# A change to a kernel

A Trainium2 kernel in raw Bass. Each change is traced through the code before it is run; then its result is given, and at the end why.

## The inputs

From the reference program:

~~~python
D_MODEL = 2048
BATCH = 1
SEQ = 512
DEPTH = 1
HEAD_DIM = 128
N_Q_HEADS = 8
N_KV_HEADS = 2
GQA_GROUP = N_Q_HEADS // N_KV_HEADS
ATTN_WIDTH = N_Q_HEADS * HEAD_DIM
KV_WIDTH = N_KV_HEADS * HEAD_DIM
WINDOW = 128
BLOCK = 128
N_BUCKETS = 32
MAX_DISTANCE = 128
HY_WIDTH = D_MODEL - ATTN_WIDTH
HY_ORDER = 2
SHORT_CONV = 3
POS_BANDS = 16
POS_EMB = 1 + 2 * POS_BANDS
FILTER_HIDDEN = 64
FAST_DECAY_PCT = 0.3
SLOW_DECAY_PCT = 1.5
DECAY_TARGET = 1e-2
MIX_WIDTH = ATTN_WIDTH + HY_WIDTH
IN_COLS = ATTN_WIDTH + 2 * KV_WIDTH + (HY_ORDER + 1) * HY_WIDTH
NORM_GROUP = 128
N_KEYS = 128
N_EXPERTS = N_KEYS * N_KEYS
PEER_HEADS = 8
PEER_QDIM = 256
PEER_QHALF = PEER_QDIM // 2
PEER_TOPK = 16
PEER_CHUNK = 128
NEG = -1e30
kernel_name = "hymba_swa_hyena_peer_deepnorm"
_drawn_inputs = setup_inputs
def setup_inputs(seed: int = 0) -> dict:
    key = jax.random.key(seed)
    ks = iter(jax.random.split(key, 40))
    beta = (8.0 * DEPTH) ** (-0.25)
    def nrm(shape, scale):
        return jax.random.normal(next(ks), shape, jnp.float32) * scale
    L = DEPTH
    return {
        "x": nrm((BATCH, SEQ, D_MODEL), 1.0),
        "ln0_g": 1.0 + nrm((D_MODEL,), 0.02),
        "ln0_b": nrm((D_MODEL,), 0.02),
        "rel_bias": nrm((N_BUCKETS, N_Q_HEADS), 0.5),
        "w_in": nrm((L, D_MODEL, IN_COLS), D_MODEL ** -0.5),
        "sink": nrm((L, N_Q_HEADS), 0.5),
        "conv_w": nrm((L, SHORT_CONV, (HY_ORDER + 1) * HY_WIDTH), 0.6),
        "conv_b": nrm((L, (HY_ORDER + 1) * HY_WIDTH), 0.02),
        "f_w1": nrm((L, POS_EMB, FILTER_HIDDEN), POS_EMB ** -0.5),
        "f_b1": nrm((L, FILTER_HIDDEN), 0.1),
        "f_freq1": 1.0 + nrm((L, FILTER_HIDDEN), 0.1),
        "f_w2": nrm((L, FILTER_HIDDEN, FILTER_HIDDEN), FILTER_HIDDEN ** -0.5),
        "f_b2": nrm((L, FILTER_HIDDEN), 0.1),
        "f_freq2": 1.0 + nrm((L, FILTER_HIDDEN), 0.1),
        "f_w3": nrm((L, FILTER_HIDDEN, HY_ORDER * 2 * HY_WIDTH), FILTER_HIDDEN ** -0.5),
        "hy_bias": nrm((L, HY_ORDER, HY_WIDTH), 0.1),
        "mix_norm_g": 1.0 + nrm((L, MIX_WIDTH), 0.02),
        "w_out": nrm((L, MIX_WIDTH, D_MODEL), beta * MIX_WIDTH ** -0.5),
        "ln1_g": 1.0 + nrm((L, D_MODEL), 0.02),
        "ln1_b": nrm((L, D_MODEL), 0.02),
        "peer_wq": nrm((L, D_MODEL, PEER_HEADS * PEER_QDIM), D_MODEL ** -0.5),
        "peer_subkeys": nrm((L, 2, N_KEYS, PEER_QHALF), PEER_QHALF ** -0.5),
        "peer_u": nrm((L, N_EXPERTS, D_MODEL), D_MODEL ** -0.5),
        "peer_v": nrm((L, N_EXPERTS, D_MODEL), beta),
        "ln2_g": 1.0 + nrm((L, D_MODEL), 0.02),
        "ln2_b": nrm((L, D_MODEL), 0.02),
    }
def setup_inputs(seed=0):
    import zlib
    import numpy as np
    out = dict(_drawn_inputs(seed))
    spreads = {}
    factors = {'sink': 64.0, 'ln2_g': 8.071, 'ln2_b': 7.757}
    for name, (base, spread) in spreads.items():
        noise = np.random.default_rng([zlib.crc32(name.encode()), seed]).standard_normal(out[name].shape)
        drawn = base * np.exp(spread * noise) if base else spread * noise
        out[name] = __import__('jax').numpy.asarray(drawn.astype(out[name].dtype))
    for name, factor in factors.items():
        out[name] = (out[name] * factor).astype(out[name].dtype)
    return out
~~~

## The kernel

This version passes the check below. Parts that the changes do not touch are left out, as marked.

~~~python
import math
from contextlib import ExitStack
import numpy as np
import concourse.bass as bass
from concourse import mybir
F32 = mybir.dt.float32
F32R = mybir.dt.float32r
U32 = mybir.dt.uint32
ALU = mybir.AluOpType
ACT = mybir.ActivationFunctionType
AX_X = mybir.AxisListType.X
P = 128
D = 2048
T = 512
KC = D // P
TT = T // P
# ... lines 17 to 21 left out
FB = 2 * T // P
PH, TOPK, NKEYS = 8, 16, 128
PAIRS = PH * TOPK
HALF = 1024
WB = 2 * HALF
# ... lines 27 to 32 stand in the diff
LOWEST = -3.0e38
TWO_PI_HI = 6.28125
TWO_PI_LO = 2.0 * math.pi - TWO_PI_HI
ROUND_MAGIC = 12582912.0
PI_BELOW = 3.1415925
class Scope(ExitStack):
    def __init__(self, nc, at, prefix=""):
        super().__init__()
        self.prefix = prefix
        self.nc, self.at, self.base = nc, at, -(-nc.sbuf_base // 64) * 64
    def sb(self, name, shape, dt=F32):
        tile = self.nc.alloc_sbuf_tensor_at(self.prefix + name, shape, dt, offset=self.base + self.at)
        self.at += -(-4 * math.prod(shape[1:]) // 64) * 64
        assert self.base + self.at <= self.nc.sbuf_usable_end, name
        return tile
    def ps(self, name, shape):
        return self.enter_context(self.nc.psum_tensor(self.prefix + name, shape, F32))
    def sem(self, name):
        sem = self.enter_context(self.nc.semaphore(self.prefix + name))
        self.callback(self.nc.sync.sem_clear, sem)
        return sem
def load_first_pieces(sp, raw, raw_landed, weights):
    for i in range(RAW):
        sp.dma_start(raw[:, i, :], weights[i // 2, :, i % 2, :]).then_inc(raw_landed[i], 16)
def split_product(pe, out, pairs, first, last):
    n = 3 * len(pairs)
    i = 0
    for s_hi, s_lo, m_hi, m_lo in pairs:
        for a, b in ((s_hi, m_hi), (s_hi, m_lo), (s_lo, m_hi)):
            mm = pe.matmul(out, a, b, start=first and i == 0, stop=last and i == n - 1)
            i += 1
    return mm
def norm_stage(nc, at, name, X, gain, bias, x_landed=None, split=None, ident=None, store=None, stored=None,
               alpha_after=False, ahead=None):
    with Scope(nc, at) as s:
# ... lines 68 to 84 left out
        hi_ready = s.sem(f"{name}_hi_ready")
        lo_ready = s.sem(f"{name}_lo_ready")
        block = s.enter_context(nc.Block())
        @block.sync
        def _(sp):
# ... lines 90 to 93 left out
            if store is not None:
                for t in range(TT):
                    sp.wait_ge(y_ready, t + 1)
                    sp.dma_start(store[t * P:(t + 1) * P, :], X[:, t, :]).then_inc(stored, 16)
        @block.vector
        def _(dve):
# ... lines 100 to 105 left out
            def statistics(t):
# ... lines 107 to 112 left out
                dve.tensor_scalar(minus_mean[:, t:t + 1], mv[:, t, 0:1], -1.0, None, ALU.mult).then_inc(var_ready, 1)
            def normalise(t):
# ... lines 115 to 120 left out
                dve.tensor_tensor(X[:, t, :], X[:, t, :], bb[:, :], ALU.add).then_inc(y_ready, 1)
            def low_parts(t):
                for q in range(4):
                    dve.wait_ge(hi_ready, 4 * t + q + 1)
                    hi = split[0][:, 4 * q:4 * q + 4, t * P:(t + 1) * P].bitcast(F32)
                    dve.tensor_tensor(split[1][:, 4 * q:4 * q + 4, t * P:(t + 1) * P],
                                      turned[:, q, :].rearrange("p (k t) -> p k t", k=4), hi,
                                      ALU.subtract).then_inc(lo_ready, 1)
# ... lines 129 to 167 left out
def projection_stage(nc, at, name, raw, raw_landed, place_free, weights, n_blocks, x_hi, x_lo, out):
    with Scope(nc, at) as s:
        w_hi = s.sb(f"{name}_w_hi", [P, 2, WB], F32R)
        w_lo = s.sb(f"{name}_w_lo", [P, 2, WB], F32R)
        acc = s.ps(f"{name}_acc", [P, 2, 512])
        hi_ready = s.sem(f"{name}_hi_ready")
        lo_ready = s.sem(f"{name}_lo_ready")
        block_done = s.sem(f"{name}_block_done")
# ... lines 176 to 179 left out
        def _(sp):
            def load(g, i):
                sp.dma_start(raw[:, i % RAW, :], weights[g * 4 + i // 2, :, i % 2, :]).then_inc(raw_landed[i % RAW], 16)
# ... lines 183 to 190 left out
        def _(act):
            def high(g, j):
                for i in (2 * j, 2 * j + 1):
                    act.wait_ge(raw_landed[i % RAW], g * 32 + 16 * (i // RAW + 1))
                    act.activation(w_hi[:, j % 2, (i % 2) * HALF:(i % 2 + 1) * HALF], raw[:, i % RAW, :],
                                   ACT.Copy).then_inc(hi_ready, 1)
            def steps(g, nexts):
                for j in range(4):
                    act.wait_ge(block_done, g * 4 + (j + 1))
                    act.activation(out[:, g * 4 + j, :], acc[:, j % 2, :], ACT.Copy).then_inc(bank_free, 1)
                    if j + 2 < nexts:
                        high(g, j + 2)
# ... lines 203 to 210 left out
        def _(dve):
            with dve.Fori(0, n_groups) as g:
                for i in range(8):
                    dve.wait_ge(hi_ready, g * 8 + (i + 1))
                    at = (i // 2) % 2, slice((i % 2) * HALF, (i % 2 + 1) * HALF)
# ... lines 216 to 218 left out
        def _(pe):
            with pe.Fori(0, n_groups) as g:
                for j in range(4):
                    pe.wait_ge(lo_ready, g * 8 + (2 * j + 2))
                    pe.wait_ge(bank_free, g * 4 + (j + 1))
                    pairs = [(w_hi[:, j % 2, k * P:(k + 1) * P], w_lo[:, j % 2, k * P:(k + 1) * P],
                              x_hi[:, k, :], x_lo[:, k, :]) for k in range(KC)]
                    split_product(pe, acc[:, j % 2, :], pairs, True, True).then_inc(block_done, 1)
def opening_stage(nc, at, x_landed, a, X0, ident, ones, hidden, bias):
    with Scope(nc, at) as s:
# ... lines 229 to 239 left out
        acc = s.ps("filter_acc", [P, 2, 512])
# ... lines 241 to 309 left out
def attention_stage(nc, at, low_at, proj, mixT, ident, bias, sink, v_tok, x1_tok, taps_dram, tap_bias_dram):
    first = NQ + 2 * NKV
    with Scope(nc, at) as s, Scope(nc, low_at) as s2:
# ... lines 313 to 333 left out
        scored = s.sem("scored")
        scores_read = s.sem("scores_read")
        max_ready = s.sem("max_ready")
        exps = s.sem("exps_ready")
# ... lines 338 to 351 left out
        PLACE = [(0, 0), (1, 0), (2, 0), (0, 256)]
# ... lines 353 to 412 left out
        def _(dve):
# ... lines 414 to 434 left out
            for i in range(NQ + 1):
                if i < NQ:
                    b = i % 2
                    dve.wait_ge(scored, i + 1)
                    for n in range(TT):
                        keys = slice(*KEYS[n])
                        last = dve.scalar_tensor_tensor(sc[:, b, n, keys], scores(n), SCALE, bias[:, i, keys],
# ... lines 442 to 469 left out
            def keep(j):
                if 0 <= j < 2 * HC:
                    act.wait_ge(conv_turned, j + 1)
                    dst = v_tok if j < HC else x1_tok
                    c = (j % HC) * P
                    act.activation(dst[:, :, c:c + P], conv_ps[:, :].rearrange("p (t c) -> p t c", t=TT),
                                   ACT.Copy).then_inc(kept, 1)
# ... lines 477 to 503 left out
def long_conv_stage(nc, at, o, proj, z_tok, x1_tok, mixT, hidden, idft, dft_dram, idft_dram, decay_dram, w3_dram,
                    hy_bias_dram, ones):
    first = NQ + 2 * NKV
    with Scope(nc, at, f"order{o}_") as s:
# ... lines 508 to 518 left out
        acc = s.ps("conv_acc", [P, 4, 512])
# ... lines 520 to 619 left out
        def _(dve):
# ... lines 621 to 643 left out
            for i in range(8):
# ... lines 645 to 653 left out
                last = dve.tensor_tensor(work[:, 1, :], ui, kr, ALU.mult)
                if j == 0:
# ... lines 656 to 658 left out
                    last = dve.tensor_tensor(work[0:1, 1, :], usp[0:1, 4, cols(c)], nyq[0:1, c, :], ALU.mult)
# ... lines 660 to 677 left out
        def _(act):
            for i, (t, d, c) in enumerate(JOBS):
# ... lines 680 to 682 left out
                src = taps_f if d == 0 else taps_b
# ... lines 684 to 687 left out
def group_norm_stage(nc, at, mixT, mix_hi, mix_lo, gain_dram, group_rows_dram, group_cols_dram, ahead):
    with Scope(nc, at) as s:
# ... lines 690 to 705 left out
        high = s.sem("mix_hi_ready")
# ... lines 707 to 739 left out
        def _(dve):
# ... lines 741 to 748 left out
            for i in range(KC + 2):
                if i < KC:
                    dve.wait_ge(spread, i + 1)
                    dve.tensor_tensor(scaled[:, i, :], scaled[:, i, :], back[:, i % 4, :], ALU.mult).then_inc(normed, 1)
                if i >= 2:
                    dve.wait_ge(high, i - 1)
                    dve.tensor_tensor(mix_lo[:, i - 2, :], scaled[:, i - 2, :], mix_hi[:, i - 2, :].bitcast(F32),
                                      ALU.subtract)
def output_stage(nc, at, raw, raw_landed, X, x_dram, weights, mix_hi, mix_lo):
    with Scope(nc, at) as s:
        w_hi = s.sb("wo_hi", [P, 2, WB], F32R)
        w_lo = s.sb("wo_lo", [P, 2, WB], F32R)
        acc = s.ps("wo_acc", [P, 8, 512])
        x_landed = s.sem("wo_x_landed")
        hi_ready = s.sem("wo_hi_ready")
        lo_ready = s.sem("wo_lo_ready")
        block_done = s.sem("wo_block_done")
# ... lines 766 to 769 left out
        def _(sp):
            def load(g, i):
                sp.dma_start(raw[:, i % RAW, :], weights[g * 4 + i // 2, :, i % 2, :]).then_inc(raw_landed[i % RAW], 16)
            with sp.Fori(0, SLICES - 1) as g:
                for i in range(8):
                    sp.wait_ge(lo_ready, g * 8 + (i + 1))
                    load(g, i + RAW)
            for i in range(8 - RAW):
                sp.wait_ge(lo_ready, (SLICES - 1) * 8 + i + 1)
                load(SLICES - 1, i + RAW)
        @block.scalar
        def _(act):
            def high(g, j):
                for i in (2 * j, 2 * j + 1):
                    act.wait_ge(raw_landed[i % RAW], g * 32 + 16 * (i // RAW + 1))
                    act.activation(w_hi[:, j % 2, (i % 2) * HALF:(i % 2 + 1) * HALF], raw[:, i % RAW, :],
                                   ACT.Copy).then_inc(hi_ready, 1)
            def steps(g, nexts):
                for j in range(4):
                    if j + 2 < nexts:
                        act.wait_ge(block_done, g * 4 + (j + 1))
                        high(g, j + 2)
            act.dma_start(X[:, :, :], x_dram.rearrange("(t p) d -> p t d", p=P)).then_inc(x_landed, 16)
# ... lines 793 to 797 left out
        def add(dve, g):
            dve.wait_ge(x_landed, 16)
            dve.wait_ge(block_done, 4 * g + 4)
            for t in range(TT):
                x = X[:, t, g * 512:(g + 1) * 512]
                dve.scalar_tensor_tensor(x, x, ALPHA, acc[:, (g % 2) * 4 + t, :], ALU.mult,
                                         ALU.add).then_inc(bank_free, 1)
        @block.vector
        def _(dve):
            def low(g, i):
                dve.wait_ge(hi_ready, g * 8 + (i + 1))
                at = (i // 2) % 2, slice((i % 2) * HALF, (i % 2 + 1) * HALF)
                dve.tensor_tensor(w_lo[:, at[0], at[1]], raw[:, i % RAW, :], w_hi[:, at[0], at[1]].bitcast(F32),
                                  ALU.subtract).then_inc(lo_ready, 1)
            for i in range(4):
                low(0, i)
            for g in range(SLICES):
# ... lines 815 to 818 left out
                if g + 1 == SLICES:
                    add(dve, g)
        @block.tensor
        def _(pe):
            for g in range(SLICES):
                for j in range(4):
                    pe.wait_ge(lo_ready, g * 8 + 2 * j + 2)
                    for t in range(TT):
                        if j == 0 and g >= 2:
                            pe.wait_ge(bank_free, 4 * (g - 2) + t + 1)
                        rows = slice(t * P, (t + 1) * P)
                        pairs = [(mix_hi[:, 4 * j + k, rows], mix_lo[:, 4 * j + k, rows],
                                  w_hi[:, j % 2, k * 512:(k + 1) * 512], w_lo[:, j % 2, k * 512:(k + 1) * 512])
# ... lines 832 to 851 stand in the diff
        picks = s.sb("picks", [P, 3, TT, PAIRS])
        total = s.sb("softmax_total", [P, PH, TT])
        acc = s.ps("wq_acc", [P, 2, 512])
        key_acc = s.ps("key_acc", [P, 2, 512])
        turn_acc = s.ps("pick_turns", [P, 3, 512])
        hi_ready = s.sem("wq_hi_ready")
        lo_ready = s.sem("wq_lo_ready")
        block_done = s.sem("wq_block_done")
        q_ready = s.sem("query_ready")
        landed = s.sem("subkeys_landed")
        scored = s.sem("keys_scored")
        kept = s.sem("scores_kept")
        ranked = s.sem("keys_ranked")
# ... lines 865 to 874 stand in the diff
            def load(g, i):
                sp.dma_start(raw[:, i % RAW, :], weights[g * 4 + i // 2, :, i % 2, :]).then_inc(raw_landed[i % RAW], 16)
            sp.dma_start(keysT[:, :, :], subkeys.rearrange("s d k -> d s k")).then_inc(landed, 16)
            sp.dma_start(iota16[:, :], iotas[:, 0:TOPK]).then_inc(landed, 16)
            with sp.Fori(0, N - 1) as g:
# ... lines 880 to 890 stand in the diff
                pe.wait_ge(kept, g * 4 + (j + 1))
                for t in range(TT):
                    mm = pe.matmul(key_acc[:, j % 2, t * P:(t + 1) * P], q[:, j, t * P:(t + 1) * P],
                                   keysT[:, j % 2, :], start=True, stop=True)
                mm.then_inc(scored, 1)
            with pe.Fori(0, N) as g:
# ... lines 897 to 908 stand in the diff
                    mm = pe.transpose(turn_acc[:, x, t * P:(t + 1) * P], picks[:, x, t, :], ident[:, :])
                mm.then_inc(turned, 1)
        @block.scalar
        def _(act):
            def high(g, j):
                for i in (2 * j, 2 * j + 1):
# ... lines 915 to 944 stand in the diff
                for i in range(8):
                    pool.wait_ge(hi_ready, g * 8 + (i + 1))
# ... lines 947 to 952 stand in the diff
            def link(ins):
                links[0] += 1
                ins.then_inc(chain, 1)
                dve.wait_ge(chain, links[0])
            def top16(values, out_v, out_i):
                for t in range(TT):
                    last = dve.max(out_v(t)[:, 0:8], values(t))
                link(last)
                for t in range(TT):
                    dve.max_index(out_i(t)[:, 0:8], out_v(t)[:, 0:8], values(t))
                for t in range(TT):
                    last = dve.match_replace(values(t), out_v(t)[:, 0:8], values(t), LOWEST)
                link(last)
                for t in range(TT):
                    last = dve.max(out_v(t)[:, 8:16], values(t))
                link(last)
                for t in range(TT):
                    last = dve.max_index(out_i(t)[:, 8:16], out_v(t)[:, 8:16], values(t))
# ... lines 971 to 979 stand in the diff
                    last = dve.tensor_tensor(cand[:, t, :].rearrange("p (a b) -> p a b", a=TOPK),
                                             best[:, t, 2 * h, :].unsqueeze(2).to_broadcast([P, TOPK, TOPK]),
                                             best[:, t, 2 * h + 1, :].unsqueeze(1).to_broadcast([P, TOPK, TOPK]),
                                             ALU.add)
                link(last)
                link(top16(lambda t: cand[:, t, :], lambda t: top[:, h, t, :], lambda t: top_i[:, h, t, :]))
                dve.tensor_scalar(part_i[:, 0, :, :], top_i[:, h, :, :], 4, None, ALU.logical_shift_right)
                dve.tensor_scalar(part_i[:, 1, :, :], top_i[:, h, :, :], 15, None, ALU.bitwise_and)
                link(dve.tensor_copy(total[:, h, :], top[:, h, :, 0]))
                dve.tensor_copy(part_f[:, :, :, :], part_i[:, :, :, :])
                dve.tensor_tensor(top[:, h, :, :], top[:, h, :, :],
                                  total[:, h, :].unsqueeze(2).to_broadcast([P, TT, TOPK]),
                                  ALU.subtract).then_inc(shifted, 1)
                dve.wait_ge(shifted, h + 1)
                for side in range(2):
                    link(dve.tensor_tensor(same[:, :, :, :], part_f[:, side, :, :].unsqueeze(3).to_broadcast([P, TT, TOPK, TOPK]),
                                           iota16[:, :].unsqueeze(1).unsqueeze(1).to_broadcast([P, TT, TOPK, TOPK]),
                                           ALU.is_equal))
                    link(dve.tensor_tensor(same[:, :, :, :], same[:, :, :, :],
# ... lines 999 to 1005 stand in the diff
                if b % 2 == 1:
                    pick(b // 2)
            dve.wait_ge(exps, PH)
            link(dve.tensor_reduce(total[:, :, :], top[:, :, :, :], AX_X, ALU.add))
            link(dve.reciprocal(total[:, :, :], total[:, :, :]))
            for h in range(PH):
                last = dve.tensor_tensor(picks[:, 2, :, h * TOPK:(h + 1) * TOPK], top[:, h, :, :],
                                         total[:, h, :].unsqueeze(2).to_broadcast([P, TT, TOPK]), ALU.mult)
            last.then_inc(picked, 1)
            for x, dst in enumerate((i1T, i2T, gT)):
                dve.wait_ge(turned, x + 1)
                dve.tensor_copy(dst[:, :], turn_acc[:, x, :])
def gate_stage(nc, at, i1T, i2T, gT, iotas, g_dram, stored, ahead):
    with Scope(nc, at) as s:
        SLOTS = 4
        iota = s.sb("iota128", [P, NKEYS])
        cols = s.sb("pick_cols", [P, 3, GT])
        hot = s.sb("onehots", [P, SLOTS, 2, 4, NKEYS])
        G = s.sb("gate_tile", [P, 2, NKEYS, GT])
        acc = s.ps("gate_acc", [P, 4, 4, NKEYS])
# ... lines 1026 to 1036 left out
        def _(sp):
            sp.dma_start(iota[:, :], iotas).then_inc(landed, 16)
            load_first_pieces(sp, *ahead)
            with sp.Fori(0, TILES // 2) as g:
                for b in range(2):
                    sp.wait_ge(bank_kept, g * (2 * BANKS) + ((b + 1) * BANKS + 4))
                    sp.dma_start(g_dram[g * 2 + b], G[:, b, :, :].rearrange("p a b -> p (a b)")).then_inc(stored[b], 16)
        @block.vector
        def _(dve):
            dve.wait_ge(landed, 16)
            with dve.Fori(0, TILES) as g:
                dve.wait_ge(fourth_ready, g * (BANKS // 4) + 1)
                dve.wait_ge(weighted, g * (3 * BANKS // 4) + 1)
                for x, src in enumerate((i1T, i2T, gT)):
                    dve.tensor_copy(cols[:, x, :], src[:, bass.ds(g * GT, GT)]).then_inc(cols_ready, 1)
# ... lines 1052 to 1067 left out
        def _(pe):
            pe.sem_inc(used, SLOTS)
# ... lines 1070 to 1081 left out
        def _(act):
            def weight(g, b, m):
# ... lines 1084 to 1086 left out
                for i in range(4):
                    part = hot[:, m % SLOTS, 1, i, :]
                    ins = act.activation(part, part, ACT.Copy, scale=cols[:, 2, 4 * m + i:4 * m + i + 1])
                ins.then_inc(weighted, 1)
            act.sem_inc(fourth_ready, 1)
            act.sem_inc(weighted, 1)
            act.sem_inc(bank_kept, 4)
            for b in range(2):
                act.sem_inc(stored[b], 16)
            with act.Fori(0, TILES // 2) as g:
                for b in range(2):
                    weight(g, b, 0)
                    act.wait_ge(stored[b], g * 16 + 16)
                    for m in range(BANKS):
                        if m + 1 < BANKS:
                            weight(g, b, m + 1)
# ... lines 1103 to 1109 stand in the diff
        G = s.sb("peer_gates", [P, 2, T // GT, 2 * GT])
        act_f = s.sb("peer_gated", [P, 2, T])
        act_hi = s.sb("peer_gated_hi", [P, GC, T], F32R)
        act_lo = s.sb("peer_gated_lo", [P, GC, T], F32R)
# ... lines 1114 to 1119 stand in the diff
        gelu_ready = s.sem("peer_gelu_ready")
        gated = s.sem("peer_gated_ready")
        gated_hi = s.sem("peer_gated_hi_ready")
        gated_lo = s.sem("peer_gated_lo_ready")
# ... lines 1124 to 1165 stand in the diff
                    act.activation(pre[:, j % 2, :], pre[:, j % 2, :], ACT.Gelu).then_inc(gelu_ready, 1)
# ... lines 1167 to 1245 stand in the diff
    with Scope(nc, 0) as s:
        ident = s.sb("ident", [P, P])
        ones = s.sb("ones", [P, P])
        x_hi = s.sb("h0T_hi", [P, KC, T], F32R)
        x_lo = s.sb("h0T_lo", [P, KC, T], F32R)
        proj = s.sb("proj", [P, IN_BLOCKS, T])
    with Scope(nc, 101 * KB) as s:
        X0 = s.sb("h0", [P, TT, D])
    with Scope(nc, 177 * KB) as s:
        bias = s.sb("bias", [P, NQ, 384])
    with Scope(nc, 189 * KB) as s:
        raw = s.sb("raw_weights", [P, RAW, HALF])
        hidden = s.sb("filter_hidden", [NFILT, T])
    with Scope(nc, 0, "w_in_") as s:
        raw_landed = [s.sem(f"landed{i}") for i in range(RAW)]
# ... lines 1261 to 1279 left out
    with Scope(nc, 1 * KB) as s:
        X = s.sb("residual", [P, TT, D])
        h_hi = s.sb("h1T_hi", [P, KC, T], F32R)
        h_lo = s.sb("h1T_lo", [P, KC, T], F32R)
        i1T = s.sb("i1T", [P, T])
        i2T = s.sb("i2T", [P, T])
        gT = s.sb("gT", [P, T])
    with Scope(nc, 0, "w_out_") as s:
        raw_landed = [s.sem(f"landed{i}") for i in range(RAW)]
        group_norm_stage(nc, W_AT, mixT, mix_hi, mix_lo, a["mix_g"], a["group_rows"], a["group_cols"],
                         ahead=(raw, raw_landed, a["w_out"]))
        output_stage(nc, W_AT, raw, raw_landed, X, a["h0_dram"], a["w_out"], mix_hi, mix_lo)
    with Scope(nc, 0, "peer_wq_") as s:
# ... lines 1293 to 1306 stand in the diff
        with nc.Block() as block:
            @block.sync
            def _(sp):
                sp.wait_ge(out_stored, 16 * TT)
def t5_bucket(rel):
# ... lines 1312 to 1316 left out
def constants():
    c = {"ident": np.eye(P), "ones": np.ones((P, P)), "iota": np.tile(np.arange(P), (P, 1))}
# ... lines 1319 to 1346 left out
def layouts(i):
# ... lines 1348 to 1353 left out
    a = {
# ... lines 1355 to 1365 left out
        "peer_v": by_slices(i["peer_v"][0]).reshape(-1, P, 2, HALF),
# ... lines 1367 to 1369 left out
def kernel(**inputs):
    import concourse.bacc as bacc
    from concourse.bass_utils import run_bass_kernel_spmd
    arrays = layouts({k: np.asarray(v) for k, v in inputs.items()})
    arrays.update(constants())
    nc = bacc.Bacc("TRN2", target_bir_lowering=False, num_devices=1)
    a = {k: nc.dram_tensor(k, v.shape, mybir.dt.from_np(v.dtype), kind="ExternalInput").ap() for k, v in arrays.items()}
# ... lines 1377 to 1382 stand in the diff
    return result.results[0]["out"].reshape(1, T, D)
~~~

## The check

Each version is built for the chip and then run in the instruction-level simulator with its race detector on. The run must end, and the outputs must be finite and agree with the reference within bounds. A version can fail by a data race, a semaphore race, a deadlock, NaN or inf, wrong values, a read of memory that it has not written, or a refusal by the build. The simulator fills memory that was never written with NaN and refuses most reads of bytes that still belong to an earlier tile.

## Change 1, to the kernel above

~~~diff
--- before.py
+++ after.py
@@ -27,6 +27,7 @@
 RAW = 4
 GROUPS = 32
 GC = 4
+AHEAD = 2
 GT = 64
 ALPHA = 2.0 ** 0.25
 NEG = -1e30
@@ -832,20 +833,22 @@
                                  for k in range(4)]
                         mm = split_product(pe, acc[:, (g % 2) * 4 + t, :], pairs, j == 0, j == 3)
                     mm.then_inc(block_done, 1)
-def routing_stage(nc, at, raw, raw_landed, weights, x_hi, x_lo, subkeys, iotas, ident, i1T, i2T, gT):
-    with Scope(nc, at) as s:
+def routing_stage(nc, at, high_at, raw, raw_landed, weights, x_hi, x_lo, subkeys, iotas, ident, i1T, i2T, gT, u_dram,
+                  pre_dram):
+    with Scope(nc, at) as s, Scope(nc, high_at) as s2:
+        PLACES = 8
         w_hi = s.sb("wq_hi", [P, 2, WB], F32R)
         w_lo = s.sb("wq_lo", [P, 2, WB], F32R)
         q = s.sb("queries", [P, 4, T])
         keysT = s.sb("subkeysT", [P, 2, NKEYS])
         iota16 = s.sb("iota16", [P, TOPK])
-        S = s.sb("key_scores", [P, 4, TT, NKEYS])
+        S = s.sb("key_scores", [P, PLACES, TT, NKEYS])
         best = s.sb("best", [P, TT, 2 * PH, TOPK])
         best_i = s.sb("best_i", [P, TT, 2 * PH, TOPK], U32)
         best_f = s.sb("best_f", [P, TT, 2 * PH, TOPK])
         cand = s.sb("candidates", [P, TT, TOPK * TOPK])
         top = s.sb("top", [P, PH, TT, TOPK])
-        top_i = s.sb("top_i", [P, PH, TT, TOPK], U32)
+        top_i = s2.sb("top_i", [P, PH, TT, TOPK], U32)
         part_i = s.sb("part_i", [P, 2, TT, TOPK], U32)
         part_f = s.sb("part_f", [P, 2, TT, TOPK])
         same = s.sb("same", [P, TT, TOPK, TOPK])
@@ -865,10 +868,12 @@
         chain = s.sem("routing_chain")
         shifted = s.sem("softmax_arg_ready")
         exps = s.sem("softmax_exp_ready")
+        ahead_stored = [s.sem(f"ahead_stored{i}") for i in range(4)]
         picked = s.sem("picks_ready")
         turned = s.sem("picks_turned")
         BLOCKS = 2 * PH
         N = BLOCKS // 4
+        CHUNKS = AHEAD * GC
         block = s.enter_context(nc.Block())
         @block.sync
         def _(sp):
@@ -880,11 +885,19 @@
                 for i in range(8):
                     sp.wait_ge(lo_ready, g * 8 + (i + 1))
                     load(g, i + RAW)
-            for i in range(8 - RAW):
-                sp.wait_ge(lo_ready, (N - 1) * 8 + i + 1)
-                load(N - 1, i + RAW)
+            for i in range(8 * (N - 1) + RAW, 8 * N + 2 * CHUNKS):
+                sp.wait_ge(lo_ready, i - RAW + 1)
+                if i < 8 * N:
+                    load(N - 1, i - 8 * (N - 1))
+                else:
+                    c = i - 8 * N
+                    sp.dma_start(raw[:, i % RAW, :], u_dram[c // 2, :, c % 2, :]).then_inc(raw_landed[i % RAW], 16)
         @block.tensor
         def _(pe):
+            def project(j):
+                pairs = [(w_hi[:, j % 2, k * P:(k + 1) * P], w_lo[:, j % 2, k * P:(k + 1) * P],
+                          x_hi[:, k, :], x_lo[:, k, :]) for k in range(KC)]
+                split_product(pe, acc[:, j % 2, :], pairs, True, True).then_inc(block_done, 1)
             def scores(g, j):
                 pe.wait_ge(landed, 32)
                 pe.wait_ge(q_ready, g * 4 + (j + 1 + 2))
@@ -897,12 +910,14 @@
                 for j in range(4):
                     pe.wait_ge(lo_ready, g * 8 + (2 * j + 2))
                     pe.wait_ge(q_ready, g * 4 + (j + 1))
-                    pairs = [(w_hi[:, j % 2, k * P:(k + 1) * P], w_lo[:, j % 2, k * P:(k + 1) * P],
-                              x_hi[:, k, :], x_lo[:, k, :]) for k in range(KC)]
-                    split_product(pe, acc[:, j % 2, :], pairs, True, True).then_inc(block_done, 1)
+                    project(j)
                     if j >= 1:
                         scores(g, j - 1)
                 scores(g, 3)
+            for c in range(CHUNKS):
+                pe.wait_ge(lo_ready, 2 * (BLOCKS + c) + 2)
+                pe.wait_ge(q_ready, BLOCKS + c + 1)
+                project(c)
             pe.wait_ge(picked, 1)
             for x in range(3):
                 for t in range(TT):
@@ -915,30 +930,42 @@
                     act.wait_ge(raw_landed[i % RAW], g * 32 + 16 * (i // RAW + 1))
                     act.activation(w_hi[:, j % 2, (i % 2) * HALF:(i % 2 + 1) * HALF], raw[:, i % RAW, :],
                                    ACT.Copy).then_inc(hi_ready, 1)
-            def keep(g, j):
+            def keep(g, j, place):
                 act.wait_ge(scored, g * 4 + (j + 1))
                 act.wait_ge(ranked, g * 4 + (j + 1))
-                act.activation(S[:, j, :, :], key_acc[:, j % 2, :].rearrange("p (t k) -> p t k", t=TT),
+                act.activation(S[:, place + j, :, :], key_acc[:, j % 2, :].rearrange("p (t k) -> p t k", t=TT),
                                ACT.Copy).then_inc(kept, 1)
-            def steps(g, nexts):
+            def steps(g, place):
                 for j in range(4):
                     act.wait_ge(block_done, g * 4 + (j + 1))
                     act.activation(q[:, j, :], acc[:, j % 2, :], ACT.Copy).then_inc(q_ready, 1)
-                    if j + 2 < nexts:
-                        high(g, j + 2)
+                    high(g, j + 2)
                     if j >= 1:
-                        keep(g, j - 1)
-                keep(g, 3)
+                        keep(g, j - 1, place)
+                keep(g, 3, place)
             act.sem_inc(q_ready, 2)
             act.sem_inc(kept, 2)
             high(0, 0)
             high(0, 1)
-            with act.Fori(0, N - 1) as g:
-                steps(g, 6)
-            steps(N - 1, 4)
-            for h in range(PH):
-                act.wait_ge(shifted, h + 1)
-                act.activation(top[:, h, :, :], top[:, h, :, :], ACT.Exp).then_inc(exps, 1)
+            with act.Fori(0, N // 2) as g2:
+                steps(g2 * 2, 0)
+                steps(g2 * 2 + 1, 4)
+            for c in range(CHUNKS):
+                act.wait_ge(block_done, BLOCKS + c + 1)
+                if c < 4:
+                    act.wait_ge(scored, BLOCKS - 4 + c + 1)
+                else:
+                    act.wait_ge(ahead_stored[c % 4], 16 * (c // 4))
+                act.activation(q[:, c % 4, :], acc[:, c % 2, :], ACT.Gelu).then_inc(q_ready, 1)
+                if c + 2 < CHUNKS:
+                    high(N, c + 2)
+                act.wait_ge(q_ready, BLOCKS + c + 1 + 2)
+                act.dma_start(pre_dram[c], q[:, c % 4, :]).then_inc(ahead_stored[c % 4], 16)
+                if c < PH:
+                    act.wait_ge(shifted, c + 1)
+                    act.activation(top[:, c, :, :], top[:, c, :, :], ACT.Exp).then_inc(exps, 1)
+            for i in range(4):
+                act.wait_ge(ahead_stored[i], 16 * CHUNKS // 4)
         @block.gpsimd
         def _(pool):
             with pool.Fori(0, N) as g:
@@ -947,6 +974,11 @@
                     at = (i // 2) % 2, slice((i % 2) * HALF, (i % 2 + 1) * HALF)
                     nc.gpsimd.tensor_tensor(w_lo[:, at[0], at[1]], raw[:, i % RAW, :],
                                             w_hi[:, at[0], at[1]].bitcast(F32), ALU.subtract).then_inc(lo_ready, 1)
+            for i in range(2 * CHUNKS):
+                pool.wait_ge(hi_ready, 8 * N + i + 1)
+                at = (i // 2) % 2, slice((i % 2) * HALF, (i % 2 + 1) * HALF)
+                nc.gpsimd.tensor_tensor(w_lo[:, at[0], at[1]], raw[:, i % RAW, :],
+                                        w_hi[:, at[0], at[1]].bitcast(F32), ALU.subtract).then_inc(lo_ready, 1)
         @block.vector
         def _(dve):
             links = [0]
@@ -971,9 +1003,9 @@
                 return last
             def rank(b):
                 dve.wait_ge(kept, b + 1 + 2)
-                top16(lambda t: S[:, b % 4, t, :], lambda t: best[:, t, b, :],
+                top16(lambda t: S[:, b % PLACES, t, :], lambda t: best[:, t, b, :],
                       lambda t: best_i[:, t, b, :]).then_inc(ranked, 1)
-                dve.wait_ge(ranked, b + 1 + 4)
+                dve.wait_ge(ranked, b + 1 + PLACES)
             def pick(h):
                 dve.tensor_copy(best_f[:, :, 2 * h:2 * h + 2, :], best_i[:, :, 2 * h:2 * h + 2, :])
                 for t in range(TT):
@@ -999,7 +1031,7 @@
                                            best_f[:, :, 2 * h + side, :].unsqueeze(2).to_broadcast([P, TT, TOPK, TOPK]),
                                            ALU.mult))
                     link(dve.tensor_reduce(picks[:, side, :, h * TOPK:(h + 1) * TOPK], same[:, :, :, :], AX_X, ALU.add))
-            dve.sem_inc(ranked, 4)
+            dve.sem_inc(ranked, PLACES)
             dve.wait_ge(landed, 32)
             for b in range(BLOCKS):
                 rank(b)
@@ -1103,7 +1135,7 @@
                         act.wait_ge(used, g * (2 * BANKS) + (b * BANKS + m + 1 + SLOTS))
                         act.activation(G[:, b, :, 4 * m:4 * m + 4], acc[:, m % 4, :, :].rearrange("p t k -> p k t"),
                                        ACT.Copy).then_inc(bank_kept, 1)
-def peer_stage(nc, at, raw, raw_landed, gates_stored, X, x_hi, x_lo, u_dram, v_dram, g_dram):
+def peer_stage(nc, at, raw, raw_landed, gates_stored, X, x_hi, x_lo, u_dram, v_dram, g_dram, pre_dram):
     with Scope(nc, at) as s:
         w_hi = s.sb("peer_w_hi", [P, GC, WB], F32R)
         w_lo = s.sb("peer_w_lo", [P, GC, WB], F32R)
@@ -1114,6 +1146,7 @@
         pre = s.ps("peer_pre", [P, 2, 512])
         acc = s.ps("peer_acc", [P, TT, 512])
         g_landed = [s.sem(f"peer_gates_landed{i}") for i in range(2)]
+        gelu_landed = [s.sem(f"peer_gelu_landed{i}") for i in range(2)]
         hi_ready = s.sem("peer_hi_ready")
         lo_ready = s.sem("peer_lo_ready")
         pre_ready = s.sem("peer_pre_ready")
@@ -1124,42 +1157,67 @@
         out_ready = s.sem("peer_out_ready")
         out_free = s.sem("peer_out_free")
         block = s.enter_context(nc.Block())
-        LAST = GROUPS - 1
+        LAST = GROUPS - AHEAD - 1
         ALL_STORED = 16 * (T // GT) // 2 + 16
+        def piece(g, i):
+            return g * 16 + (8 * AHEAD + i)
+        def chunk(g, j):
+            return g * GC + (GC * AHEAD + j)
+        def bank(g, i):
+            return g * 16 + (16 * AHEAD + i)
         @block.sync
         def _(sp):
             def load(g, i):
                 q, half = i // 2 % 8, i % 2
                 src = u_dram if q < GC else v_dram
-                sp.dma_start(raw[:, i % RAW, :], src[(g + i // 16) * GC + q % GC, :, half, :]
+                sp.dma_start(raw[:, i % RAW, :], src[(g + (i // 16 + AHEAD)) * GC + q % GC, :, half, :]
                              ).then_inc(raw_landed[i % RAW], 16)
+            for n in range(RAW, 8 * AHEAD + RAW):
+                sp.wait_ge(lo_ready, n - RAW + 1)
+                if n < 8 * AHEAD:
+                    sp.dma_start(raw[:, n % RAW, :], v_dram[n // 2, :, n % 2, :]).then_inc(raw_landed[n % RAW], 16)
+                else:
+                    load(0, n - 8 * AHEAD)
             with sp.Fori(0, LAST) as g:
                 for i in range(16):
-                    sp.wait_ge(lo_ready, g * 16 + (i + 1))
+                    sp.wait_ge(lo_ready, piece(g, i + 1))
                     load(g, i + RAW)
             for i in range(16 - RAW):
-                sp.wait_ge(lo_ready, LAST * 16 + i + 1)
+                sp.wait_ge(lo_ready, piece(LAST, i + 1))
                 load(LAST, i + RAW)
         @block.gpsimd
         def _(pool):
-            def load(g, k):
-                pool.dma_start(G[:, k, :, :], g_dram[:, :, g * 2 + k, :].rearrange("n p x -> p n x")
+            def load(group, k):
+                pool.dma_start(G[:, k, :, :], g_dram[:, :, group * 2 + k, :].rearrange("n p x -> p n x")
                                ).then_inc(g_landed[k], 16)
             for b in range(2):
                 pool.wait_ge(gates_stored[b], ALL_STORED)
-            for k in range(2):
-                load(0, k)
+            for c in range(GC * AHEAD):
+                if c >= 2:
+                    pool.wait_ge(gated_lo, c - 1)
+                pool.dma_start(act_f[:, c % 2, :], pre_dram[c]).then_inc(gelu_landed[c % 2], 16)
+                if c < 2:
+                    load(0, c)
+                elif c % 2 == 1:
+                    load((c + 1) // 4, (c + 1) // 2 % 2)
+            pool.wait_ge(gated_lo, GC * AHEAD)
+            load(AHEAD, 1)
             with pool.Fori(0, LAST) as g:
                 for k in range(2):
-                    pool.wait_ge(gated, g * GC + (2 * k + 2 + 2))
-                    load(g + 1, k)
+                    pool.wait_ge(gated, chunk(g, 2 * k + 2 + 2))
+                    load(g + (1 + AHEAD), k)
         @block.scalar
         def _(act):
+            def high_piece(turn, j, i):
+                act.wait_ge(raw_landed[i % RAW], turn)
+                act.activation(w_hi[:, j, (i % 2) * HALF:(i % 2 + 1) * HALF], raw[:, i % RAW, :],
+                               ACT.Copy).then_inc(hi_ready, 1)
             def high(g, q):
                 for i in (2 * q, 2 * q + 1):
-                    act.wait_ge(raw_landed[i % RAW], g * 64 + 16 * (i // RAW + 1))
-                    act.activation(w_hi[:, q % GC, (i % 2) * HALF:(i % 2 + 1) * HALF], raw[:, i % RAW, :],
-                                   ACT.Copy).then_inc(hi_ready, 1)
+                    high_piece(g * 64 + 16 * (i // RAW + 1 + 2 * AHEAD), q % GC, i)
+            def high_v(a, j):
+                for i in (2 * j, 2 * j + 1):
+                    high_piece(16 * (2 * a + i // RAW + 1), j, i)
             def steps(g, more):
                 for j in range(GC):
                     act.wait_ge(pre_ready, g * GC + (j + 1))
@@ -1167,79 +1225,108 @@
                     high(g, GC + j)
                 if more:
                     for j in range(GC):
-                        act.wait_ge(out_ready, g * 16 + (4 * j + 4))
+                        act.wait_ge(out_ready, bank(g, 4 * j + 4))
                         high(g + 1, j)
             for j in range(GC):
                 if j == 2:
                     act.wait_ge(gates_stored[0], ALL_STORED)
-                high(0, j)
+                high_v(0, j)
+            for a in range(AHEAD):
+                for j in range(GC):
+                    act.wait_ge(out_ready, 16 * a + 4 * j + 4)
+                    if a + 1 < AHEAD:
+                        high_v(a + 1, j)
+                    else:
+                        high(0, j)
             with act.Fori(0, LAST) as g:
                 steps(g, True)
             steps(LAST, False)
         @block.vector
         def _(dve):
+            def low_piece(count, j, i):
+                dve.wait_ge(hi_ready, count)
+                part = slice((i % 2) * HALF, (i % 2 + 1) * HALF)
+                dve.tensor_tensor(w_lo[:, j, part], raw[:, i % RAW, :], w_hi[:, j, part].bitcast(F32),
+                                  ALU.subtract).then_inc(lo_ready, 1)
             def low(g, q):
                 for i in (2 * q, 2 * q + 1):
-                    dve.wait_ge(hi_ready, g * 16 + (i + 1))
-                    part = slice((i % 2) * HALF, (i % 2 + 1) * HALF)
-                    dve.tensor_tensor(w_lo[:, q % GC, part], raw[:, i % RAW, :], w_hi[:, q % GC, part].bitcast(F32),
-                                      ALU.subtract).then_inc(lo_ready, 1)
+                    low_piece(piece(g, i + 1), q % GC, i)
+            def low_v(a, j):
+                for i in (2 * j, 2 * j + 1):
+                    low_piece(8 * a + i + 1, j, i)
+            def gate(count, pair, gelu, j):
+                if j % 2 == 0:
+                    dve.wait_ge(g_landed[j // 2], pair)
+                dve.tensor_tensor(act_f[:, j % 2, :].rearrange("p (n t) -> p n t", t=GT),
+                                  gelu.rearrange("p (n t) -> p n t", t=GT),
+                                  G[:, j // 2, :, (j % 2) * GT:(j % 2 + 1) * GT], ALU.mult).then_inc(gated, 1)
+                dve.wait_ge(gated, count + (1 + 2))
+                dve.tensor_copy(act_hi[:, j, :], act_f[:, j % 2, :]).then_inc(gated_hi, 1)
+                dve.wait_ge(gated_hi, count + 1)
+                dve.tensor_tensor(act_lo[:, j, :], act_f[:, j % 2, :], act_hi[:, j, :].bitcast(F32),
+                                  ALU.subtract).then_inc(gated_lo, 1)
+            def add(count, j):
+                for t in range(TT):
+                    dve.wait_ge(out_ready, count + (t + 1))
+                    x = X[:, t, j * 512:(j + 1) * 512]
+                    dve.tensor_tensor(x, x, acc[:, t, :], ALU.add).then_inc(out_free, 1)
             def steps(g, more):
                 for j in range(GC):
                     dve.wait_ge(gelu_ready, g * GC + (j + 1))
-                    if j % 2 == 0:
-                        dve.wait_ge(g_landed[j // 2], g * 16 + 16)
-                    dve.tensor_tensor(act_f[:, j % 2, :].rearrange("p (n t) -> p n t", t=GT),
-                                      pre[:, j % 2, :].rearrange("p (n t) -> p n t", t=GT),
-                                      G[:, j // 2, :, (j % 2) * GT:(j % 2 + 1) * GT], ALU.mult).then_inc(gated, 1)
-                    dve.wait_ge(gated, g * GC + (j + 1 + 2))
-                    dve.tensor_copy(act_hi[:, j, :], act_f[:, j % 2, :]).then_inc(gated_hi, 1)
-                    dve.wait_ge(gated_hi, g * GC + (j + 1))
-                    dve.tensor_tensor(act_lo[:, j, :], act_f[:, j % 2, :], act_hi[:, j, :].bitcast(F32),
-                                      ALU.subtract).then_inc(gated_lo, 1)
+                    gate(chunk(g, j), g * 16 + 16 * (AHEAD + 1), pre[:, j % 2, :], j)
                     low(g, GC + j)
                 for j in range(GC):
-                    for t in range(TT):
-                        dve.wait_ge(out_ready, g * 16 + (4 * j + t + 1))
-                        x = X[:, t, j * 512:(j + 1) * 512]
-                        dve.tensor_tensor(x, x, acc[:, t, :], ALU.add).then_inc(out_free, 1)
+                    add(bank(g, 4 * j), j)
                     if more:
                         low(g + 1, j)
             dve.sem_inc(gated, 2)
             dve.sem_inc(out_free, 4)
             dve.wait_ge(gates_stored[0], ALL_STORED)
-            for j in range(GC):
-                if j == 2:
-                    dve.wait_ge(gates_stored[1], ALL_STORED)
-                low(0, j)
+            dve.wait_ge(gates_stored[1], ALL_STORED)
+            for a in range(AHEAD):
+                for j in range(GC):
+                    if a == 0:
+                        low_v(0, j)
+                    dve.wait_ge(gelu_landed[j % 2], 16 * (2 * a + j // 2 + 1))
+                    gate(GC * a + j, 16 * (a + 1), act_f[:, j % 2, :], j)
+                for j in range(GC):
+                    add(16 * a + 4 * j, j)
+                    if a + 1 < AHEAD:
+                        low_v(a + 1, j)
+                    else:
+                        low(0, j)
             with dve.Fori(0, LAST) as g:
                 steps(g, True)
             steps(LAST, False)
         @block.tensor
         def _(pe):
-            with pe.Fori(0, GROUPS) as g:
+            def slices(pieces, chunks_before, banks_before, first_parts):
                 for j in range(GC):
-                    pe.wait_ge(lo_ready, g * 16 + (2 * j + 2))
-                    pe.wait_ge(gated, g * GC + (j + 1))
-                    pairs = [(w_hi[:, j, k * P:(k + 1) * P], w_lo[:, j, k * P:(k + 1) * P], x_hi[:, k, :],
-                              x_lo[:, k, :]) for k in range(KC)]
-                    split_product(pe, pre[:, j % 2, :], pairs, True, True).then_inc(pre_ready, 1)
-                for j in range(GC):
-                    pe.wait_ge(lo_ready, g * 16 + (8 + 2 * j + 2))
+                    pe.wait_ge(lo_ready, pieces + (2 * j + 2))
                     def products(t, chunks):
                         rows = slice(t * P, (t + 1) * P)
                         pairs = [(act_hi[:, c, rows], act_lo[:, c, rows], w_hi[:, j, c * 512:(c + 1) * 512],
                                   w_lo[:, j, c * 512:(c + 1) * 512]) for c in chunks]
                         return split_product(pe, acc[:, t, :], pairs, chunks[0] == 0, chunks[-1] == GC - 1)
-                    for chunks in (((0, 1, 2), (3,)) if j == 0 else ((0, 1, 2, 3),)):
+                    for chunks in (first_parts if j == 0 else ((0, 1, 2, 3),)):
                         if j == 0:
-                            pe.wait_ge(gated_lo, g * GC + (chunks[-1] + 1))
+                            pe.wait_ge(gated_lo, chunks_before + (chunks[-1] + 1))
                         for t in range(TT):
                             if chunks[0] == 0:
-                                pe.wait_ge(out_free, g * 16 + (4 * j + t + 1))
+                                pe.wait_ge(out_free, banks_before + (4 * j + t + 1))
                             mm = products(t, chunks)
                             if chunks[-1] == GC - 1:
                                 mm.then_inc(out_ready, 1)
+            for a in range(AHEAD):
+                slices(8 * a, GC * a, 16 * a, ((0,), (1,), (2,), (3,)))
+            with pe.Fori(0, GROUPS - AHEAD) as g:
+                for j in range(GC):
+                    pe.wait_ge(lo_ready, piece(g, 2 * j + 2))
+                    pe.wait_ge(gated, chunk(g, j + 1))
+                    pairs = [(w_hi[:, j, k * P:(k + 1) * P], w_lo[:, j, k * P:(k + 1) * P], x_hi[:, k, :],
+                              x_lo[:, k, :]) for k in range(KC)]
+                    split_product(pe, pre[:, j % 2, :], pairs, True, True).then_inc(pre_ready, 1)
+                slices(piece(g, 8), chunk(g, 0), bank(g, 0), ((0, 1, 2), (3,)))
 KB = 1024
 def build(nc, a):
     W_AT = 137 * KB
@@ -1293,14 +1380,15 @@
         raw_landed = [s.sem(f"landed{i}") for i in range(RAW)]
         norm_stage(nc, W_AT, "norm1", X, a["ln1_g"], a["ln1_b"], split=(h_hi, h_lo), ident=ident, alpha_after=True,
                    ahead=(raw, raw_landed, a["peer_wq"]))
-        routing_stage(nc, 103 * KB, raw, raw_landed, a["peer_wq"], h_hi, h_lo, a["subkeysT"], a["iota"], ident, i1T, i2T,
-                      gT)
-    with Scope(nc, 0, "peer_u_") as s:
+        routing_stage(nc, 103 * KB, 205 * KB, raw, raw_landed, a["peer_wq"], h_hi, h_lo, a["subkeysT"], a["iota"],
+                      ident, i1T, i2T, gT, a["peer_u"], a["pre_dram"])
+    with Scope(nc, 0, "peer_uv_") as s:
         raw_landed = [s.sem(f"landed{i}") for i in range(RAW)]
         gates_stored = [s.sem(f"gates_stored{i}") for i in range(2)]
         gate_stage(nc, 103 * KB, i1T, i2T, gT, a["iota"], a["g_dram"].rearrange("n p c x -> n p (c x)"), gates_stored,
-                   ahead=(raw, raw_landed, a["peer_u"]))
-        peer_stage(nc, 97 * KB, raw, raw_landed, gates_stored, X, h_hi, h_lo, a["peer_u"], a["peer_v"], a["g_dram"])
+                   ahead=(raw, raw_landed, a["peer_v"]))
+        peer_stage(nc, 97 * KB, raw, raw_landed, gates_stored, X, h_hi, h_lo, a["peer_u"], a["peer_v"], a["g_dram"],
+                   a["pre_dram"])
     with Scope(nc, 0, "out_") as s:
         out_stored = s.sem("stored")
         norm_stage(nc, W_AT, "norm2", X, a["ln2_g"], a["ln2_b"], store=a["out"], stored=out_stored)
@@ -1377,6 +1465,7 @@
     a["out"] = nc.dram_tensor("out", (T, D), F32, kind="ExternalOutput").ap()
     a["h0_dram"] = nc.dram_tensor("h0_dram", (T, D), F32).ap()
     a["bias_rows"] = nc.dram_tensor("bias_rows", (NQ, P, 512), F32).ap()
+    a["pre_dram"] = nc.dram_tensor("pre_dram", (AHEAD * GC, P, T), F32).ap()
     a["g_dram"] = nc.dram_tensor("g_dram", (T // GT, P, NKEYS // 2, 2 * GT), F32).ap()
     build(nc, a)
     result = run_bass_kernel_spmd(nc, [arrays], core_ids=[0])
~~~

### Trace

1. Hunks in order.
- Constant `AHEAD = 2`.
- `routing_stage` header: second scope `s2` at `high_at`; `S` goes from 4 to 8 places; `top_i` moves to `s2`.
- Semaphores `ahead_stored[0..3]`; `CHUNKS = 8`.
- SP: tail loop now streams `u_dram` pieces into `raw`.
- PE: `project(j)` helper and 8 further projections in `acc`.
- ACT: `keep` with a place, loop unrolled by two, Gelu into `q`, stores to `pre_dram`, Exp interleaved.
- Pool: 16 more low parts. DVE: `PLACES` replaces 4.
- `peer_stage`: counts shifted by `AHEAD`; two groups read `pre_dram` into `act_f`, using `gelu_landed`; PE `slices`.
- `build`/`kernel`: new arguments, first pieces from `peer_v`, `pre_dram` of (8, P, T).

2. Space in `routing_stage`. Question: do 8 places of `S` still fit below what lives above? `Scope.sb` rounds each size to 64 bytes. Bytes per partition:
- `w_hi`, `w_lo`: 2 x 16384 = 32768
- `q`: 8192, running 40960
- `keysT`: 1024, 41984
- `iota16`: 64, 42048
- `S` 8*4*128*4 = 16384, 58432
- `best`, `best_i`, `best_f`: 3 x 4096, 70720
- `cand`: 4096, 74816
- `top`: 2048, 76864
- `part_i`, `part_f`: 512 each, 77888
- `same`: 4096, 81984
- `picks` 3*4*128*4 = 6144, 88128
- `total` 8*4*4 = 128, 88256

The scope starts at 103 * 1024 = 105472, so it ends at 105472 + 88256 = 193728. `raw` stands in `with Scope(nc, 189 * KB)`, at 193536, and runs 16384 bytes to 205 KB. The scope exceeds the start of `raw` by 192 bytes. Before the change the sum was 88256 - 8192 + 2048 = 82112, ending at 187584, which is clear.

3. Does the base differ between the two scopes? Both use `nc.sbuf_base` rounded to 64 and place by explicit offset. Nothing printed moves that base between them, and the layout's neighbours agree with a common base: `X` 1..33 KB, `h_hi` to 65, `h_lo` to 97, the three [P, T] tiles to 103 KB. So the overlap is real. `picks` covers 187456..193600, its last 64 bytes being elements 0..15 of `raw[:, 0, :]`. `total` covers 193600..193728, elements 16..47 of `raw[:, 0, :]`. The assert in `sb` only compares with `sbuf_usable_end`, above both, so it does not stop this.

4. `top_i` in `s2` at 205 KB takes 2048 bytes, where `hidden` lay with the same size. Its end, 207 KB, was already allocated, and `hidden` belongs to the filter and long convolution, earlier stages. That move closes.

5. Are the overlapping accesses ordered by accident? The first is in `pick(0)`, after `rank(1)`: `link(dve.tensor_copy(total[:, h, :], top[:, h, :, 0]))` writes elements 16..19 of `raw` slot 0. `rank(1)` waited `kept` at 4, which is two initial increments plus blocks 0 and 1. ACT issues `keep(0, 1)` in the step j = 2, after `high(0, 4)`, so ACT's copy of piece 8 (slot 0) comes earlier in its stream. Pool then reads piece 8: `raw[:, i % RAW, :]` minus `w_hi`, after `hi_ready` 9. DVE waits nothing on `lo_ready`. SP loads piece 12 into slot 0 after `lo_ready` 9, again with no wait on DVE. Hence the DVE write of `total` is ordered against neither Pool's read nor the DMA's write.

6. The same for the read: `total[:, h, :].unsqueeze(2)` in the subtraction follows a DVE link only. A DMA of 1024 elements into slot 0 may land between. Middle trip: for `pick(3)`, b = 7, slot 0 receives pieces 28, 32, 36 around that time, gated by `lo_ready`, ACT and PE progress. The 8 places let ACT run up to eight blocks beyond `ranked`. Nothing separates each piece from each `total` write. At the end, `tensor_reduce(total...)` writes all 32 elements after `exps` 8. By then ACT has passed `q_ready` of its last chunk, so that late use is past the stream; the earlier ones are not. Values are damaged too: `total` inside a weight piece gives a wrong `w_lo`, and a piece over `total` shifts the softmax. A shift constant across the 16 candidates would cancel later, but the weight damage would not.

7. SP counts: i from 28 to 47, waits `lo_ready` 25 to 44. `u_dram` pieces 0..15 fall in slot i % 4. ACT `high(3, 4)` waits 96 + 16*3 = 144 for piece 32, its ninth landing: 9*16 = 144. `high(4, 7)` has i = 15: 128 + 64 = 192 = 12 landings. Closed.

8. Routing buffers: chunk c projects after `q_ready` c + 17, counting two initial increments, so block c + 14 is drained from the same bank. Reuse of `q[:, c]` for c < 4 waits `scored` 13 + c, the reader of that slot; later chunks wait the former store at 16. The store itself waits `q_ready` c + 19, its producer. `keep` place 0 or 4 matches b % 8, and `ranked` starts at 8. Exp runs for c = 0..7, giving `exps` 8. No cycle: DVE's earlier picks need only `kept`.

9. `ahead_stored` is 32 at the end for each of four, and ACT waits it. `pre_dram` is therefore complete before the later block.

10. Peer stage. SP handles n = 4..19: v pieces to 15, then group 2's u pieces 0..3. The loop's first wait is `lo_ready` 17 before `load(0, 4)`. `LAST` = 29, so the highest group is 31. G loads: groups 0 (both halves), c = 3 gives (1,0), c = 5 gives (1,1), c = 7 gives (2,0), then (2,1); the loop continues at 3. `gated_lo` 2 and 4 cover the readers for c = 3 and 5. `act_f` refill at c waits `gated_lo` c - 1, the last reader of chunk c - 2. `gelu_landed` targets run 16 to 64 per parity.

11. Peer PE: `slices(0..)` waits `lo_ready` 2, `gated_lo` 1..4 and `out_free` 1 against four initial increments. In the loop, `piece(0, 2)` = 18, `chunk(0, 1)` = 9, `bank(0, 0)` = 32. Each agrees with two groups already done. `act_hi` rewritten for the next group follows `add` of all 16 banks by DVE, so PE has read it. Closed.

12. Weighing. The semaphore arithmetic holds. The fault is the 192-byte overlap from step 2: `total` shares bytes with `raw` slot 0 while DMA, Pool and ACT use that slot. No wait orders the DVE writes with them on any schedule, so the race detector is forecast to report it during the first pick, ahead of any comparison of values. Wrong values would be the fallback; refusal by the build is unlikely because the only printed check is the upper end.

Verdict before the run: it fails with a data race (chance of passing: 4 in 100).

### Result

The version failed with a data race.

~~~text
RaceCondition: Single-core race (core 0)
WRITE(softmax_total_4555) without proper synchronization with prior op WRITE(raw_weights_56) that updates peer_wq_landed0 to 64, but this WRITE only waited on peer_wq_landed0 >= 48. The prior op is SDMA packets on HWDGE queue of SP (qSPDynamicHW) engines 0,1,2,3,4,5,6,7,8,9,10,11,12,13,14,15 (#154 on engine 0).
Prior Instruction I-4579 :  SP DMACopy out=[dt.float32@raw_weights_56_set:[[4096, 128], [1, 1024]], R64[SP_bcreg0_lo:SP_bcreg0_hi]] in=[dt.float32@peer_wq_set:R[SP_tmp_4577][[2048, 128], [1, 1024]], R64[SP_bcreg0_lo:SP_bcreg0_hi]] queue=qSPDynamicHW mode=Copy oob_is_err=True cce_op=AluOpType.bypass single_packet=False ant_dge_precooked=True  update:S[peer_wq_landed0]+=16
Current Instruction I-5730 : DVE TensorCopy out=[dt.float32@softmax_total_4555_set:[[32, 128], [1, 4]]] in=[dt.float32@top_4549_set:[[512, 128], [16, 4]]]  update:S[routing_chain]++1
~~~

## Trying a fix

Steps 2 and 5 found it: DVE's write of `softmax_total_4555` (I-5730) meets piece 12's load (I-4579), the fourth landing in slot 0, 64, with only 48 waited. The 192 bytes must go; `cand` and `same` never live together, so sharing frees 4096.

~~~diff
--- before.py
+++ after.py
@@ -852,5 +852,5 @@
         part_i = s.sb("part_i", [P, 2, TT, TOPK], U32)
         part_f = s.sb("part_f", [P, 2, TT, TOPK])
-        same = s.sb("same", [P, TT, TOPK, TOPK])
+        same = cand[:, :, :].rearrange("p t (a b) -> p t a b", a=TOPK)
         picks = s.sb("picks", [P, 3, TT, PAIRS])
         total = s.sb("softmax_total", [P, PH, TT])
~~~

The routing scope now sums to 84160 bytes and ends at 189632, below `raw` at 193536. New risk: `same` overwrites `cand`. The link after `top16` covers its last reader, and the link after each reduction covers `same` before the next pick rewrites `cand`, all on DVE. The view has the old shape. The remaining doubt is a fault in the peer stage that this race hid; its recounted waits agree, so a pass is likely. Chance of passing: 88 in 100.

The patched version passed the check.

The run confirms that this build runs clean and agrees with the reference in the simulator; the patched version was not run on a chip. The patch cures the fault: no routing buffer reaches `raw` any longer. The same line moves the tail of `picks` off slot 0 as well. That tail raced with nothing, because only the last products, after `dve.wait_ge(exps, PH)`, write it, and the stream through `raw` is past by then. It gives up no overlap and no part of the change, since DVE's links already separated `cand` and `same`.

## Why change 1 failed

The deciding rule comes from the code: buffers placed by explicit offset and live together must share no byte, and `sb` asserts only the upper end. Before the change, free space between the scope's end and `raw` protected these lines; no semaphore did. A chip would be harmed too: DMA and DVE write the same bytes unordered, so a weight or a shift can be lost.

The trace in hindsight. Step 2 decided it with the byte sum, and step 5 named the write and the load that the message pairs.

Step 12 is false in "No wait orders the DVE writes with them on any schedule". The landings of pieces 0, 4 and 8 are ordered before the first pick, through ACT's wait in `high(0, 4)` and the `kept` wait of `rank(1)`, and step 6 itself orders the last `tensor_reduce` after the stream. The same landings make "Nothing separates each piece from each `total` write" in step 6 too wide. In the first pick the unordered partners include Pool's read of piece 8 and the next uses of the slot, where piece 12 is the first unordered landing.

Step 3 rested on a common base with parts of `build` left out; the message's pair of tensors settles that doubt. The counts of steps 7 to 11 recount correctly, and the patched version keeps them unchanged.

To carry over. When a buffer grows in a scope placed by explicit offset, add the scope up in bytes and compare its end with the start of the next live buffer, not only with the limit that the allocator asserts.
